# A change to a kernel

A Trainium2 kernel in raw Bass. Each change is traced through the code before it is run; then its result is given, and at the end why.

## The inputs

From the reference program:

~~~python
D_MODEL = 1024
BATCH = 1
SEQ = 1024
DEPTH = 1
NORM_EPS = 1e-6
RWKV_HEAD = 64
RWKV_HEADS = 8
RWKV_DIM = RWKV_HEADS * RWKV_HEAD
DECAY_LORA = 64
ICLR_LORA = 64
GATE_LORA = 160
GN_EPS = 64e-5
MLA_HEADS = 8
Q_LORA = 256
KV_LORA = 128
NOPE_DIM = 64
ROPE_DIM = 32
V_DIM = 64
ROPE_THETA = 10000.0
Q_BLOCK = 128
D_FF = 4 * D_MODEL
RWKV_SIZES = (RWKV_DIM, RWKV_DIM, RWKV_DIM, DECAY_LORA, ICLR_LORA, GATE_LORA)
RWKV_COLS = 3 * RWKV_DIM + DECAY_LORA + ICLR_LORA + GATE_LORA
IN_SIZES = (RWKV_COLS, Q_LORA, KV_LORA, ROPE_DIM, D_MODEL, D_MODEL)
IN_COLS = RWKV_COLS + Q_LORA + KV_LORA + ROPE_DIM + 2 * D_MODEL
kernel_name = 'hybrid_rwkv7_mla_gated_block'
_drawn_inputs = setup_inputs
def setup_inputs(seed: int = 0) -> dict:
    key = jax.random.key(seed)
    ks = jax.random.split(key, 32)
    f32 = jnp.float32
    L = DEPTH
    def nrm(k, shape, scale):
        return jax.random.normal(k, shape, f32) * scale
    def gain(k, shape):
        return 1.0 + 0.05 * jax.random.normal(k, shape, f32)
    return {
        'x': jax.random.normal(ks[0], (BATCH, SEQ, D_MODEL), f32),
        'positions': jnp.broadcast_to(jnp.arange(SEQ, dtype=jnp.int32)[None, :], (BATCH, SEQ)),
        'norm_mix': gain(ks[1], (L, D_MODEL)),
        'w_in': nrm(ks[2], (L, D_MODEL, IN_COLS), D_MODEL ** -0.5),
        'mu_shift': jax.random.uniform(ks[3], (L, RWKV_COLS), f32, 0.0, 1.0),
        'w0': jax.random.uniform(ks[4], (L, RWKV_DIM), f32, -6.0, 1.0),
        'w_up': nrm(ks[5], (L, DECAY_LORA, RWKV_DIM), 0.5 * DECAY_LORA ** -0.5),
        'a0': nrm(ks[6], (L, RWKV_DIM), 0.5),
        'a_up': nrm(ks[7], (L, ICLR_LORA, RWKV_DIM), 0.5 * ICLR_LORA ** -0.5),
        'g_up': nrm(ks[8], (L, GATE_LORA, RWKV_DIM), GATE_LORA ** -0.5),
        'k_k': 0.85 + 0.05 * jax.random.normal(ks[9], (L, RWKV_DIM), f32),
        'k_a': gain(ks[10], (L, RWKV_DIM)),
        'r_k': nrm(ks[11], (L, RWKV_HEADS, RWKV_HEAD), 0.1),
        'ln_w': gain(ks[12], (L, RWKV_DIM)),
        'ln_b': nrm(ks[13], (L, RWKV_DIM), 0.02),
        'w_o_rwkv': nrm(ks[14], (L, RWKV_DIM, D_MODEL), RWKV_DIM ** -0.5),
        'q_norm': gain(ks[15], (L, Q_LORA)),
        'w_uq': nrm(ks[16], (L, Q_LORA, MLA_HEADS * (NOPE_DIM + ROPE_DIM)), Q_LORA ** -0.5),
        'kv_norm': gain(ks[17], (L, KV_LORA)),
        'w_ukv': nrm(ks[18], (L, KV_LORA, MLA_HEADS * (NOPE_DIM + V_DIM)), KV_LORA ** -0.5),
        'w_o_mla': nrm(ks[19], (L, MLA_HEADS * V_DIM, D_MODEL), (MLA_HEADS * V_DIM) ** -0.5),
        'w_out': nrm(ks[20], (L, D_MODEL, D_MODEL), D_MODEL ** -0.5),
        'norm_ffn': gain(ks[21], (L, D_MODEL)),
        'w_ff_up': nrm(ks[22], (L, D_MODEL, D_FF), D_MODEL ** -0.5),
        'w_ff_down': nrm(ks[23], (L, D_FF, D_MODEL), D_FF ** -0.5),
        'norm_final': gain(ks[24], (D_MODEL,)),
    }
def setup_inputs(seed=0):
    import zlib
    import numpy as np
    out = dict(_drawn_inputs(seed))
    spreads = {}
    factors = {'w_up': 7.22,
     'k_k': 29.616,
     'k_a': 3.076,
     'ln_w': 17.054,
     'ln_b': 40.959,
     'q_norm': 8.0,
     'kv_norm': 8.0,
     'norm_ffn': 3.563,
     'r_k': 3.512}
    for name, (base, spread) in spreads.items():
        noise = np.random.default_rng([zlib.crc32(name.encode()), seed]).standard_normal(out[name].shape)
        drawn = base * np.exp(spread * noise) if base else spread * noise
        out[name] = jnp.asarray(drawn.astype(out[name].dtype))
    for name, factor in factors.items():
        out[name] = (out[name] * factor).astype(out[name].dtype)
    return out
~~~

## The kernel

This version passes the check below. Parts that the changes do not touch are left out, as marked.

~~~python
import numpy as np
import concourse.bass as bass
from concourse import mybir
from contextlib import ExitStack
F32, F32R, I32 = mybir.dt.float32, mybir.dt.float32r, mybir.dt.int32
ALU = mybir.AluOpType
ACT = mybir.ActivationFunctionType
AXX = mybir.AxisListType.X
P = 128
T, D, FF = 1024, 1024, 4096
NT, KD, NF = T // P, D // P, FF // P
HALF = 512
# ... lines 13 to 18 left out
NRC = -(-RWKV_COLS // P)
# ... lines 20 to 27 left out
GC = 2 * D // P
G0 = NRC
# ... lines 30 to 55 left out
        self.sem, self.base, self.n = sem, 0, 0
# ... lines 57 to 66 left out
def program(nc, a, out):
    ctx = ExitStack()
    top = {}
    def place(at_kb, *tensors):
        with ExitStack() as here:
            if at_kb:
                here.enter_context(nc.sbuf_tensor(f"gap{len(top)}", [P, int(at_kb * KB)], F32))
            got = [here.enter_context(nc.sbuf_tensor(n, s, t)) for n, s, t in tensors]
        used = at_kb + sum(int(np.prod(s[1:])) for _, s, _ in tensors) / KB
        top[tensors[0][0]] = used
        assert used <= 207, (tensors[0][0], used)
        return got
    def sem(name):
        return ctx.enter_context(nc.semaphore(name))
    with ctx:
        (ident, vcol, vrow, bones, small, cneg, cmask, cosv, sinv, kr, rope_t,
         lam, sbon) = place(
            0, ("ident", [P, P], F32), ("vcol", [P, 64], F32), ("vrow", [P, P], F32), ("bones", [P, P], F32),
            ("small", [P, 256], F32), ("cneg", [P, P], F32), ("cmask", [P, 2, 256], F32),
            ("cosv", [P, NT, 16], F32), ("sinv", [P, NT, 16], F32),
            ("kr", [P, NT, ROPE], F32), ("rope_t", [P, 4, NH, 16], F32),
            ("lam", [P, RC, NC], F32), ("sbon", [P, NT, RC, 2], F32))
        assert top["ident"] <= 11
        uT = place(11, ("uT_hi", [P, KD, T], F32R), ("uT_lo", [P, KD, T], F32R))
        xt, xjunk = place(75, ("xt", [P, NT, D], F32), ("xjunk", [P, D], F32))
        wc_raw, wc_hi, wc_lo, cnat = place(
            111, ("wc_raw", [P, KD, CC], F32), ("wc_hi", [P, KD, CC], F32R), ("wc_lo", [P, KD, CC], F32R),
            ("cnat", [P, NT, CC], F32))
        cT = place(163, ("cT_hi", [P, 3, T], F32R), ("cT_lo", [P, 3, T], F32R))
        uq_raw, ukv_raw = place(188, ("uq_raw", [P, 2, NH * QH], F32), ("ukv_raw", [P, NH * P], F32))
        invf, posr, posi, ang, ang_n = place(
            198, ("invf", [P, 16], F32), ("posr", [P, P], F32), ("posi", [P, P], I32),
            ("ang", [P, NT, 16], F32), ("ang_n", [P, NT, 16], F32))
        uq_hi, uq_lo, ukv_hi, ukv_lo = place(
            75, ("uq_hi", [P, 2, NH * QH], F32R), ("uq_lo", [P, 2, NH * QH], F32R),
            ("ukv_hi", [P, NH * P], F32R), ("ukv_lo", [P, NH * P], F32R))
        qT, kT, q_nat = place(95, ("qT", [P, NH, T], F32), ("kT", [P, NH, T], F32), ("q_nat", [P, NH, QH], F32))
        vm, k_nat = place(188, ("vm", [P, NT, NH * VD], F32), ("k_nat", [P, NH, QH], F32))
        pexp, pT, onat = place(75, ("pexp", [P, 2, T], F32), ("pT", [P, 2, NT, P], F32), ("onat", [P, 2, RD], F32))
        oT, = place(172, ("oT", [P, 4, T], F32))
        w_raw, w_hi, w_lo = place(75, ("w_raw", [P, 2, KD, P], F32), ("w_hi", [P, 2, KD, P], F32R), ("w_lo", [P, 2, KD, P], F32R))
        zbuf, zdif = place(99, ("zbuf", [P, 2, T + 1], F32), ("zdif", [P, T], F32))
        z, = place(112, ("z", [P, NRC, T], F32))
        iclr, kk, rn, cum = place(144, ("iclr", [P, T], F32), ("kk", [P, T], F32), ("rn", [P, T], F32), ("cum", [P, T], F32))
        einv, = place(164, ("einv", [P, T], F32))
        gbuf, edec = place(99, ("gbuf", [P, 2, T], F32), ("edec", [P, NC, CH + 1], F32))
        bT, aT, wau = place(172, ("bT", [P, RC, T], F32), ("aT", [P, RC, T], F32), ("wau", [P, P], F32))
        zz, lc, lp, xs, xprod = place(
            11, ("zz", [P, NT * NH, P], F32), ("lc", [P, NT, NH, BL], F32), ("lp", [P, 2, BL, BL], F32),
            ("xs", [P, 2, BL, BL], F32), ("xprod", [P, 2, 256], F32))
        mq_even, y1, q2_even, taw, tat = place(
            43, ("mq_even", [P, 2, RC, 512], F32), ("y1", [P, 2, 256], F32), ("q2_even", [P, 256], F32),
            ("taw", [P, 2, RC, 256], F32), ("tat", [P, 2, RC, P], F32))
        nat, mq_odd = place(75, ("nat", [P, 2, RC, 4, P], F32), ("mq_odd", [P, 2, RC, 512], F32))
        mq = (mq_even, mq_odd)
        wv = (cosv[:].rearrange("p i j -> p (i j)"), sinv[:].rearrange("p i j -> p (i j)"))
        q2 = (q2_even[:], kr[:].rearrange("p i j -> p (i j)"))
        lnw, lnb, stmp = place(107, ("lnw", [P, RD], F32), ("lnb", [P, RD], F32), ("stmp", [P, RC, RH], F32))
        vT, usb, state = place(
            144, ("vT", [P, RC, T], F32), ("usb", [P, 2, RD], F32), ("state", [P, 4, RC, P], F32))
        yc, ysq = place(204, ("yc", [P, RD], F32), ("ysq", [P, 256], F32))
        yin = place(11, ("yin_hi", [P, RC, T], F32R), ("yin_lo", [P, RC, T], F32R))
        oin = place(43, ("oin_hi", [P, RC, T], F32R), ("oin_lo", [P, RC, T], F32R))
        gT, oraw = place(75, ("gT", [P, RC, T], F32), ("oraw", [P, RC, T], F32))
        wo_raw, wo_hi, wo_lo = place(107, ("wo_raw", [P, 2, 2, RC, P], F32), ("wo_hi", [P, 2, 2, RC, P], F32R),
                                     ("wo_lo", [P, 2, 2, RC, P], F32R))
        mg = place(75, ("mg_hi", [P, KD, T], F32R)) + place(131, ("mg_lo", [P, KD, T], F32R))
# ... lines 134 to 140 stand in the diff
        hT = place(11, ("hT_hi", [P, KD, T], F32R), ("hT_lo", [P, KD, T], F32R))
        f_hi, f_lo = place(75, ("f_hi", [P, 2, 2, T], F32R), ("f_lo", [P, 2, 2, T], F32R))
        up_raw, up_hi, up_lo = place(107, ("up_raw", [P, 2, KD, P], F32), ("up_hi", [P, 2, KD, P], F32R), ("up_lo", [P, 2, KD, P], F32R))
        dn_hi, dn_lo = place(131, ("dn_hi", [P, 2, 2, D], F32R), ("dn_lo", [P, 2, 2, D], F32R))
        dn_raw, frelu = place(195, ("dn_raw", [P, 2, D], F32), ("frelu", [P, T], F32))
        nfin, = place(131, ("nfin", [P, D], F32))
        l_dram = nc.dram_tensor("l_spill", [NT * NH, P, BL], F32)
        x_dram = nc.dram_tensor("x_spill", [NT * NH, 2, 2, BL, BL], F32)
        v_dram = nc.dram_tensor("v_spill", [P, RC, T], F32)
        g_dram = nc.dram_tensor("g_spill", [P, 2, T], F32)
# ... lines 151 to 157 stand in the diff
        s_vt = sem("vcol_transposed")
# ... lines 159 to 165 stand in the diff
        s_wch = sem("wc_hi_done")
        s_wcl = sem("wc_lo_done")
        s_cp = sem("c_projected")
        s_ce = sem("c_evacuated")
        s_pos = sem("positions_loaded")
        s_posf = sem("positions_float")
        s_post = sem("positions_transposed")
        s_sin = sem("angles_and_sines")
        s_css = sem("c_squares")
        s_crt = sem("c_roots")
        s_cn = sem("c_normed")
        s_ct = sem("c_transposed")
        s_cth = sem("cT_hi_done")
        s_ctl = sem("cT_lo_done")
        s_u = sem("up_weights_loaded")
        s_uh = sem("up_hi_done")
        s_ul = sem("up_lo_done")
        s_kr = sem("k_rope_rotated")
        s_qp = sem("qkv_projected")
        s_qe = sem("qkv_evacuated")
        s_ro = sem("qk_rotated")
        s_qt = sem("qk_transposed")
        s_qte = sem("qkT_evacuated")
        s_sc = sem("scores_done")
        s_mx = sem("negated_max_done")
        s_ex = sem("exp_done")
        s_pt = sem("probs_transposed")
        s_pe0 = sem("pT_first_evacuated")
        s_pe1 = sem("pT_second_evacuated")
        s_pv = sem("pv_done")
        s_on = sem("o_normed")
        s_ot = sem("o_transposed")
        s_ote = sem("oT_evacuated")
        s_cst2 = sem("masks_made")
        s_w = [sem(f"w_slot{b}_loaded") for b in range(2)]
        s_wh = sem("w_hi_done")
        s_wl = sem("w_lo_done")
        s_pj = sem("chunk_half_projected")
        s_ze = sem("chunk_half_evacuated")
        s_z0 = sem("zbuf_zeroed")
        s_sh = sem("tokens_shifted")
        s_spo = sem("o_spilled")
        s_spv = sem("v_spilled")
        s_spg = sem("g_spilled")
        s_zs = sem("tanh_and_g_sigmoid")
        s_gs = [sem(f"gates_slot{b}_stored") for b in range(2)]
        s_bias = sem("chunk_biases_placed")
        s_wau = sem("wau_loaded")
        s_pre = sem("w_and_a_projected")
        s_sg = sem("decay_and_iclr_sigmoids")
        s_cum = sem("decay_summed")
        s_e = sem("decay_exps")
        s_sq = sem("kk_squared")
        s_sq2 = sem("kk_square_summed")
        s_rc = sem("kk_norm_clamped")
# ... lines 221 to 272 left out
        s_po = sem("branches_projected")
        s_mga = sem("branch_halves_read")
        s_mt = sem("merged_sum")
# ... lines 276 to 294 left out
        with nc.Block() as block:
            @block.sync
            def _(sp):
                for i in range(NT):
                    sp.dma_start(xt[:, i, :], x_d[i]).then_inc(s_x[i], 16)
# ... lines 300 to 307 left out
                sp.wait_ge(s_pv, NT * NH)
                for n in range(2):
                    load_w(n, n, n * P)
                with sp.Fori(1, NRC // 2) as j:
                    for b in range(2):
                        sp.wait_ge(s_wl, 2 * j + (b - 1))
                        load_w(2 * j + b, b, j * (2 * P) + b * P)
                sp.wait_ge(s_wl, NRC - 2)
                load_w(NRC - 1, 0, (NRC - 1) * P)
                sp.wait_ge(s_sh, 3 * RC)
                sp.dma_start(v_dram[:], z[:, 2 * RC:3 * RC, :]).then_inc(s_spv, 16)
                with sp.Fori(0, GC // 4) as c:
                    for q in range(4):
                        sp.wait_ge(s_wl, 4 * c + (G0 + q - 1))
                        load_w(G0 + q, (G0 + q) % 2, c * (4 * P) + (GATE0 + q * P))
                sp.wait_ge(s_ew, RC)
                sp.dma_start(vT[:], v_dram[:]).then_inc(s_v, 16)
                sp.dma_start(lnw[:], a["ln_w"][0:1, :].partition_broadcast(P)).then_inc(s_ln, 16)
                sp.dma_start(lnb[:], a["ln_b"][0:1, :].partition_broadcast(P)).then_inc(s_ln, 16)
                sp.wait_ge(s_lea, 2 * NT)
                sp.wait_ge(s_led, 2 * NT)
                sp.dma_start(l_dram[:].rearrange("n p s -> p n s"), lc[:].rearrange("p i h s -> p (i h) s")).then_inc(s_ls, 16)
                sp.wait_ge(s_ls, 16)
                sp.dma_start(lp[:].rearrange("p b t s -> p (b t s)"),
                             l_dram[:].rearrange("n (c r) s -> (n c) (r s)", c=2)).then_inc(s_lp, 16)
                sp.wait_ge(s_xd, 1)
                sp.dma_start(x_dram[:].rearrange("n c b s t -> (n c) (b s t)"), xs[:].rearrange("p b s t -> p (b s t)")).then_inc(s_xst, 16)
                sp.wait_ge(s_xst, 16)
                sp.wait_ge(s_z0z, 1)
                for r in range(4):
                    sp.dma_start(zz[32 * r:32 * r + 32, :, 32 * r:32 * r + 32],
                                 x_dram[:, r // 2, r % 2].rearrange("n s t -> s n t")).then_inc(s_zz, 16)
                wo_d = [a[n][0].rearrange("(k p) n -> p k n", p=P) for n in ("w_o_rwkv", "w_o_mla")]
                sp.wait_ge(s_tm, RC * NT)
                sp.dma_start(gup[:, 0, :], a["g_up"][0][0:P, :]).then_inc(s_gup, 16)
                sp.dma_start(gup[0:LORA_G - P, 1, :], a["g_up"][0][P:LORA_G, :]).then_inc(s_gup, 16)
                sp.dma_start(sg2[:], g_dram[:]).then_inc(s_gup, 16)
                sp.wait_ge(s_ym, NT)
                sp.dma_start(oraw[:], o_dram[:]).then_inc(s_or, 16)
                def load_wo(n, b):
                    for w in range(2):
                        sp.dma_start(wo_raw[:, b, w], wo_d[w][:, :, bass.ds(n * P, P)]).then_inc(s_x[0 + b], 16)
                def load_gates(n, b):
                    for w in range(2):
                        sp.dma_start(sgate[:, b, w, :], gate_dram[bass.ds(n + w * KD, 1)].rearrange("o p t -> p (o t)")).then_inc(s_x[2 + b], 16)
                sp.wait_ge(s_pn, NT)
                for b in range(2):
                    load_wo(b, b)
                    load_gates(b, b)
                with sp.Fori(1, KD // 2) as j:
                    for b in range(2):
                        sp.wait_ge(s_ul, 3 + 2 * j + (b - 1))
                        load_wo(2 * j + b, b)
                        sp.wait_ge(s_mt, 4 * j + (2 * b - 2))
# ... lines 362 to 370 stand in the diff
                up_d = a["w_ff_up"][0].rearrange("(k p) n -> p k n", p=P)
                dn_d = a["w_ff_down"][0].rearrange("(m p) n -> p m n", p=P)
                sp.wait_ge(s_wl, (G0 + GC) + KD)
                def load_up(n, b):
                    sp.dma_start(up_raw[:, b], up_d[:, :, bass.ds(n * P, P)]).then_inc(s_x[6 + b], 16)
                for b in range(2):
                    load_up(b, b)
                sp.dma_start(dn_raw[:], dn_d[:, 0:2, :]).then_inc(s_dn, 16)
                with sp.Fori(1, NG) as g:
                    for b in range(2):
                        sp.wait_ge(s_ul, (3 + KD) + 2 * g + (b - 1))
                        load_up(2 * g + b, b)
                    sp.wait_ge(s_ctl, (6 + RC) + g)
                    sp.dma_start(dn_raw[:], dn_d[:, bass.ds(2 * g, 2), :]).then_inc(s_dn, 16)
                sp.wait_ge(s_dm, 2 * NT * (NG - 1))
                sp.dma_start(nfin[:], a["norm_final"].rearrange("(o n) -> o n", o=1).partition_broadcast(P)).then_inc(s_nf, 16)
                out_d = out[0].rearrange("(i p) d -> i p d", p=P)
                for i in range(NT):
                    sp.wait_ge(s_fin, i + 1)
                    sp.dma_start(out_d[i], hacc[:, i, :]).then_inc(s_out, 16)
                sp.wait_ge(s_out, 16 * NT)
            @block.gpsimd
            def _(pool):
                pch(pool, nc.gpsimd.memset(ident[:], 0.0))
                nc.gpsimd.affine_select(out=ident[:], in_=ident[:], compare_op=ALU.not_equal, fill=1.0, base=0,
                                        pattern=[[-1, P]], channel_multiplier=1).then_inc(s_const, 1)
                for j in range(ROPE // 2):
                    ins = nc.gpsimd.memset(invf[:, j:j + 1], float(INV_FREQ[j]))
                ins.then_inc(s_const, 1)
                pch(pool, nc.gpsimd.memset(cneg[:], 0.0))
                nc.gpsimd.affine_select(out=cneg[:], in_=cneg[:], compare_op=ALU.is_ge, fill=NEG, base=0,
                                        pattern=[[-1, P]], channel_multiplier=1).then_inc(s_cst2, 1)
                def rotate(x1, x2, o1, o2, cos, sin, t):
                    nc.gpsimd.tensor_tensor(t[0], x1, cos, ALU.mult)
                    nc.gpsimd.tensor_tensor(t[1], x2, sin, ALU.mult)
                    nc.gpsimd.tensor_tensor(t[2], x2, cos, ALU.mult)
                    pch(pool, nc.gpsimd.tensor_tensor(t[3], x1, sin, ALU.mult))
                    nc.gpsimd.tensor_tensor(o1, t[0], t[1], ALU.subtract)
                    return nc.gpsimd.tensor_tensor(o2, t[2], t[3], ALU.add)
                pool.wait_ge(s_sin, 4)
                pool.wait_ge(s_ce, NT)
                flat = [rope_t[:, j, :, :] for j in range(4)]
                rotate(cnat[:, :, QL + KVL:QL + KVL + 16], cnat[:, :, QL + KVL + 16:CC], kr[:, :, 0:16], kr[:, :, 16:32],
                       cosv[:], sinv[:], flat).then_inc(s_kr, 1)
                pool.wait_ge(s_kr, 1)
                for i in range(NT):
                    pool.wait_ge(s_qe, 5 * (i + 1))
                    cb = cosv[:, i:i + 1, :].to_broadcast([P, NH, 16])
                    sb = sinv[:, i:i + 1, :].to_broadcast([P, NH, 16])
                    x1, x2 = q_nat[:, :, NOPE:NOPE + 16], q_nat[:, :, NOPE + 16:QH]
                    rotate(x1, x2, x1, x2, cb, sb, flat)
                    nc.gpsimd.tensor_scalar(k_nat[:, :, NOPE:QH], kr[:, i:i + 1, :].to_broadcast([P, NH, ROPE]),
                                            1.0, 0.0, ALU.mult, ALU.add).then_inc(s_ro, 1)
                nc.gpsimd.memset(bones[:], 0.0).then_inc(s_bo, 1)
# ... lines 425 to 438 left out
                def store_gates(c):
                    for q in range(4):
                        slot = (G0 + q) % 2
                        pool.wait_ge(s_ze, 8 * c + (2 * (G0 + q) + 2))
# ... lines 443 to 460 left out
                pool.wait_ge(s_pj, 2 * (G0 + GC))
# ... lines 462 to 486 left out
            def evac_second(act, u):
# ... lines 488 to 490 left out
                nc.scalar.activation(pT[:, u % 2, 4:i + 1, :], ps[7][:, 0:(i - 3) * P].rearrange("p (b q) -> p b q", q=P),
                                     ACT.Copy).then_inc(s_pe1, 1)
            @block.scalar
            def _(act):
# ... lines 495 to 507 left out
                for i in range(NT):
                    act.wait_ge(s_x[i], 16)
# ... lines 510 to 515 left out
                for n in range(2 * KD):
                    g, k = n // KD, n % KD
                    act.wait_ge(s_tr, n + 1)
# ... lines 519 to 521 left out
                    nc.scalar.activation(uT[0][:, k, g * HALF:(g + 1) * HALF], ps[n % 4][:], ACT.Copy,
                                         scale=vcol[:, c:c + 1]).then_inc(s_hi, 1)
                act.wait_ge(s_wc, 16)
                for k in range(KD):
                    nc.scalar.activation(wc_hi[:, k, :], wc_raw[:, k, :], ACT.Copy).then_inc(s_wch, 1)
# ... lines 527 to 529 left out
                for i in range(NT):
                    act.wait_ge(s_cp, i + 1)
                    nc.scalar.activation(cnat[:, i, :], ps[4 + i % 2][:, 0:CC], ACT.Copy).then_inc(s_ce, 1)
# ... lines 533 to 544 left out
                for k in range(2):
                    nc.scalar.activation(uq_hi[:, k, :], uq_raw[:, k, :], ACT.Copy).then_inc(s_uh, 1)
                nc.scalar.activation(ukv_hi[:], ukv_raw[:], ACT.Copy).then_inc(s_uh, 1)
                for n in range(6):
# ... lines 549 to 551 left out
                    nc.scalar.activation(cT[0][:, c, g * HALF:(g + 1) * HALF], ps[n % 4][:], ACT.Copy,
                                         scale=vcol[:, v:v + 1]).then_inc(s_cth, 1)
                def evac_qkv(i):
# ... lines 555 to 557 left out
                    for b in range(2):
                        nc.scalar.activation(q_nat[:, 4 * b:4 * b + 4, :],
                                             ps[b][:, 0:4 * QH].rearrange("p (h q) -> p h q", q=QH),
                                             ACT.Copy).then_inc(s_qe, 1)
                    for b in range(2):
                        act.wait_ge(s_qp, 4 * i + 3 + b)
                        kv = ps[2 + b][:].rearrange("p (h c) -> p h c", c=P)
                        nc.scalar.activation(k_nat[:, 4 * b:4 * b + 4, 0:NOPE], kv[:, :, 0:NOPE],
                                             ACT.Copy).then_inc(s_qe, 1)
                        last = nc.scalar.activation(vm[:, i, b * 256:(b + 1) * 256].rearrange("p (h c) -> p h c", c=VD),
                                                    kv[:, :, NOPE:P], ACT.Copy)
                    last.then_inc(s_qe, 1)
                act.wait_ge(s_kr, 1)
                for i in range(NT):
                    evac_qkv(i)
                    for b in range(2):
                        act.wait_ge(s_qt, 4 * i + 3 + b)
                        nc.scalar.activation(kT[0:QH, 4 * b:4 * b + 4, i * P:(i + 1) * P],
                                             ps[6 + b][0:QH, :].rearrange("p (h t) -> p h t", t=P),
                                             ACT.Copy).then_inc(s_qte, 1)
# ... lines 578 to 594 left out
                def round_w(slot, loads, pe_done):
# ... lines 596 to 598 left out
                    nc.scalar.activation(w_hi[:, slot], w_raw[:, slot], ACT.Copy).then_inc(s_wh, 1)
                def evac_z(slot, pj, sh):
                    for g in range(2):
# ... lines 602 to 604 left out
                        nc.scalar.activation(zbuf[:, slot, 1 + g * HALF:1 + (g + 1) * HALF], ps[2 * slot + g][:],
                                             ACT.Copy).then_inc(s_ze, 1)
# ... lines 607 to 616 left out
                round_w(1, 16 * (G0 // 2 + 1), 2 * (G0 - 1))
# ... lines 618 to 624 left out
                def rwkv_chunk(c, last):
                    def gate(q):
                        n = G0 + q
# ... lines 628 to 634 left out
                    def round_gate(q):
                        n = G0 + q
                        round_w(n % 2, 32 * c + 16 * (n // 2 + 1), 8 * c + 2 * (n - 1))
                    for w, name in enumerate(("w0", "a0")):
                        ins = nc.scalar.activation(small[:, 250 + w:251 + w], vcol[:, bass.ds(c + VAT[name], 1)], ACT.Copy)
# ... lines 640 to 674 left out
                for n in range(2 * NT):
                    act.wait_ge(s_lm, n + 1)
                    for r in (0, 32):
                        ins = nc.scalar.activation(lc[r:r + 32, n // 2, n % 2:NH:2, :],
                                                   ps[n % 2][r:r + 32, :].rearrange("p (h s) -> p h s", s=P)[:, :, r:r + 32],
                                                   ACT.Copy)
                    ins.then_inc(s_lea, 1)
                def nat_evac(s):
# ... lines 683 to 687 left out
                    nc.scalar.activation(nat[:, i % 2, c], ps[0][:].rearrange("p (w v) -> p w v", v=P), ACT.Copy).then_inc(s_nat, 1)
# ... lines 689 to 691 left out
                def evac_y(i):
                    act.wait_ge(s_ytm, i + 1)
                    nc.scalar.activation(vT[:, :, i * P:(i + 1) * P], ps[7][:].rearrange("p (c t) -> p c t", t=P), ACT.Copy).then_inc(s_yt, 1)
# ... lines 695 to 701 left out
                def tat_evac(s):
                    i, c = divmod(s, RC)
                    act.wait_ge(s_tm, s + 1)
                    nc.scalar.activation(tat[:, i % 2, c, :], ps[3 + s % 2][:, 0:P], ACT.Copy).then_inc(s_tat, 1)
                for s in range(RC * NT):
                    i, c = divmod(s, RC)
                    act.wait_ge(s_wm, s + 1)
                    nc.scalar.activation(wv[s % 2], ps[3 + s % 2][:, 0:P], ACT.Copy).then_inc(s_we, 1)
                    act.wait_ge(s_y1m, s + 1)
                    nc.scalar.activation(y1[:, s % 2, :], ps[3 + s % 2][:, 0:256], ACT.Copy).then_inc(s_y1, 1)
                    if s:
                        tat_evac(s - 1)
                    if c == 1 and i >= 2:
                        root_y(i - 2)
                    if s + 1 < RC * NT:
                        nat_evac(s + 1)
                    if c == 2 and i >= 2:
                        evac_y(i - 2)
                    if c == 3 and i >= 1:
                        square_y(i - 1, 0)
                    if c == 0 and i >= 2:
                        square_y(i - 2, 1)
                tat_evac(RC * NT - 1)
                square_y(NT - 2, 1)
                root_y(NT - 2)
                evac_y(NT - 2)
                square_y(NT - 1, 0)
                square_y(NT - 1, 1)
                root_y(NT - 1)
                for n in range(2 * RC):
                    if n == 4:
                        evac_y(NT - 1)
                    act.wait_ge(s_gm, n + 1)
                    c, g = n // 2, n % 2
                    nc.scalar.activation(gT[:, c, g * HALF:(g + 1) * HALF], ps[n % 6][:], ACT.Copy).then_inc(s_ge, 1)
                act.wait_ge(s_or, 16)
                for c in range(RC):
                    nc.scalar.activation(oin[0][:, c, :], oraw[:, c, :], ACT.Copy).then_inc(s_wch, 1)
                def round_wo(b, loads, po):
                    act.wait_ge(s_x[0 + b], 16 + loads)
                    if po is not None:
                        act.wait_ge(s_po, po)
                    nc.scalar.activation(wo_hi[:, b], wo_raw[:, b], ACT.Copy).then_inc(s_uh, 1)
                def merged_hi(n, m0):
                    for g in range(2):
                        act.wait_ge(s_mt, m0 + (g + 1))
                        act.wait_ge(s_ctl, 6 + RC)
                        nc.scalar.activation(mg[0][:, bass.ds(n, 1), g * HALF:(g + 1) * HALF], mtmp[:, g, :], ACT.Copy).then_inc(s_mgh, 1)
                round_wo(0, 32, None)
                round_wo(1, 32, None)
                for c in range(RC):
                    act.wait_ge(s_yg, c + 1)
                    nc.scalar.activation(yin[0][:, c, :], vT[:, c, :], ACT.Copy).then_inc(s_cth, 1)
                merged_hi(0, 0)
                round_wo(0, 64, 2)
                merged_hi(1, 2)
                with act.Fori(1, KD // 2 - 1) as j:
                    round_wo(1, 32 * j + 32, 4 * j)
                    merged_hi(2 * j, 4 * j)
                    round_wo(0, 32 * j + 64, 4 * j + 2)
                    merged_hi(2 * j + 1, 4 * j + 2)
                round_wo(1, 16 * KD, 2 * (KD - 2))
# ... lines 764 to 771 stand in the diff
                        act.wait_ge(s_ss, NT + i)
                    nc.scalar.activation(hjunk[:], hacc[:, i, :], ACT.Square, accum_out=small[:, i:i + 1]).then_inc(s_ss, 1)
                act.wait_ge(s_rt, 2 + 1)
                nc.scalar.activation(small[:, 16:24], small[:, 8:16], ACT.Sqrt).then_inc(s_rt, 1)
                for n in range(2 * KD):
                    g, k = n // KD, n % KD
                    act.wait_ge(s_tr, 2 * KD + n + 1)
                    c = VAT["norm_ffn"] + k
                    nc.scalar.activation(hT[0][:, k, g * HALF:(g + 1) * HALF], ps[n % 4][:], ACT.Copy,
                                         scale=vcol[:, c:c + 1]).then_inc(s_hi, 1)
                def round_up(b, loads, f):
                    act.wait_ge(s_x[6 + b], 16 + loads)
                    if f is not None:
                        act.wait_ge(s_f, f)
                    nc.scalar.activation(up_hi[:, b], up_raw[:, b], ACT.Copy).then_inc(s_uh, 1)
                def round_dn(b, loads, dm):
                    act.wait_ge(s_dn, loads)
                    if dm is not None:
                        act.wait_ge(s_dm, dm)
                    nc.scalar.activation(dn_hi[:, b], dn_raw[:], ACT.Copy).then_inc(s_cth, 1)
                def square(par, q, f0, dm):
                    if dm is not None:
                        act.wait_ge(s_dm, dm)
                    for h in range(2):
                        sl = slice(h * HALF, (h + 1) * HALF)
                        act.wait_ge(s_f, f0 + (2 * q + h + 1))
                        act.wait_ge(s_fl, f0 + (2 * q + h - 1) if not isinstance(f0, int) or f0 + 2 * q + h >= 1 else 0)
                        nc.scalar.activation(frelu[:, sl], ps[2 * q + h][:], ACT.Relu).then_inc(s_fr, 1)
                        act.wait_ge(s_fr, f0 + (2 * q + h + 1))
                        nc.scalar.activation(frelu[:, sl], frelu[:, sl], ACT.Square).then_inc(s_fe, 1)
                        act.wait_ge(s_fe, f0 + (2 * q + h + 1))
                        nc.scalar.activation(f_hi[:, par, q, sl], frelu[:, sl], ACT.Copy).then_inc(s_fh, 1)
                def ffn_act(g, par, first, last):
                    round_up(1, 16 * g + 16, None if first else 4 * g)
                    square(par, 0, 4 * g, None if first and par == 0 else (2 * NT * (g - 1) if not (isinstance(g, int) and g < 2) else None))
                    round_dn(par, 16 * g + 16, None if isinstance(g, int) and g < 2 else 2 * NT * (g - 1))
                    if not last:
                        round_up(0, 16 * g + 32, 4 * g + 2)
                    square(par, 1, 4 * g, None)
                round_up(0, 16, None)
                ffn_act(0, 0, True, False)
                ffn_act(1, 1, False, False)
                with act.Fori(1, NG // 2 - 1) as j:
                    ffn_act(2 * j, 0, False, False)
                    ffn_act(2 * j + 1, 1, False, False)
                ffn_act(NG - 2, 0, False, False)
                ffn_act(NG - 1, 1, False, True)
                for i in range(NT):
                    act.wait_ge(s_da, 2 * NT * (NG - 1) + 2 * i + 2)
                    act.wait_ge(s_ss, NT + NT + i)
                    nc.scalar.activation(hjunk2[:], hacc[:, i, :], ACT.Square, accum_out=small[:, 32 + i:33 + i]).then_inc(s_ss, 1)
                    act.wait_ge(s_rt, 2 + 3 + 2 * i)
                    nc.scalar.activation(small[:, 48 + i:49 + i], small[:, 40 + i:41 + i], ACT.Sqrt).then_inc(s_rt, 1)
            @block.vector
            def _(dve):
# ... lines 827 to 848 left out
                def final(i):
                    dve.wait_ge(s_ss, NT + NT + i + 1)
                    nc.vector.tensor_scalar(small[:, 40 + i:41 + i], small[:, 32 + i:33 + i], 1.0 / D, NORM_EPS, ALU.mult,
# ... lines 852 to 857 left out
                nc.vector.tensor_scalar(small[:, 8:16], small[:, 0:8], 1.0 / D, NORM_EPS, ALU.mult,
# ... lines 859 to 960 left out
                def rest_w(slot, wh):
                    dve.wait_ge(s_wh, wh)
                    nc.vector.tensor_tensor(w_lo[:, slot], w_raw[:, slot], w_hi[:, slot].bitcast(F32),
                                            ALU.subtract).then_inc(s_wl, 1)
# ... lines 965 to 985 left out
                rest_w(1, G0 + 1)
                shift(NRC - 1, 0, 2 * NRC)
                dve.wait_ge(s_z0, 2)
                def elementwise(c, last):
# ... lines 990 to 994 left out
                    rest_w((G0 + 1) % 2, 4 * c + (G0 + 2))
# ... lines 996 to 1001 left out
                    rest_w((G0 + 2) % 2, 4 * c + (G0 + 3))
# ... lines 1003 to 1009 left out
                    rest_w((G0 + 3) % 2, 4 * c + (G0 + 4))
# ... lines 1011 to 1019 left out
                    if not last:
                        rest_w((G0 + 4) % 2, 4 * c + (G0 + 5))
# ... lines 1022 to 1102 left out
                dve.wait_ge(s_gs[0], 16 * GC // 2)
                dve.wait_ge(s_gs[1], 16 * GC // 2)
# ... lines 1105 to 1131 left out
                    if c == 3 and i >= 1:
                        y_center(i - 1)
                solved(RC * NT - 1)
                u_add(NC - 2)
                y_squares(NT - 2, 0)
                y_var(NT - 2)
                state_update(NC - 2)
                y_scale(NT - 2)
                u_add(NC - 1)
                y_center(NT - 1)
                y_squares(NT - 1, 0)
                y_var(NT - 1)
                y_scale(NT - 1)
                dve.wait_ge(s_yt, NT)
                for c in range(RC):
                    dve.wait_ge(s_ge, 2 * c + 2)
                    nc.vector.tensor_tensor(vT[:, c, :], vT[:, c, :], gT[:, c, :], ALU.mult).then_inc(s_yg, 1)
                for c in range(RC):
                    dve.wait_ge(s_wch, KD + c + 1)
                    nc.vector.tensor_tensor(oin[1][:, c, :], oraw[:, c, :], oin[0][:, c, :].bitcast(F32), ALU.subtract).then_inc(s_wcl, 1)
                def rest_wo(b, woh):
                    dve.wait_ge(s_uh, 3 + woh)
                    nc.vector.tensor_tensor(wo_lo[:, b], wo_raw[:, b], wo_hi[:, b].bitcast(F32), ALU.subtract).then_inc(s_ul, 1)
                def merge(n, b, loads, m0, lo_prev):
                    for g in range(2):
                        sl = slice(g * HALF, (g + 1) * HALF)
                        dve.wait_ge(s_po, m0 + (g + 1))
                        if g == 0:
                            dve.wait_ge(s_x[2 + b], 16 + loads)
                        banks = 4 * b + 2 * g
                        dch(dve, nc.vector.tensor_tensor(mtmp[:, g, :], ps[banks][:], sgate[:, b, 0, sl], ALU.mult))
                        dch(dve, nc.vector.tensor_tensor(sgate[:, b, 1, sl], ps[banks + 1][:], sgate[:, b, 1, sl], ALU.mult))
                        nc.vector.tensor_tensor(mtmp[:, g, :], mtmp[:, g, :], sgate[:, b, 1, sl], ALU.add).then_inc(s_mt, 1)
                        dve.wait_ge(s_mt, m0 + (g + 1))
                        dve.wait_ge(s_mgh, m0 + (g + 1))
                        nc.vector.tensor_tensor(mg[1][:, bass.ds(n, 1), sl].squeeze(1), mtmp[:, g, :],
                                                mg[0][:, bass.ds(n, 1), sl].squeeze(1).bitcast(F32), ALU.subtract).then_inc(s_mgl, 1)
                rest_wo(0, 1)
                rest_wo(1, 2)
                for c in range(RC):
                    dve.wait_ge(s_cth, 6 + c + 1)
                    nc.vector.tensor_tensor(yin[1][:, c, :], vT[:, c, :], yin[0][:, c, :].bitcast(F32), ALU.subtract).then_inc(s_ctl, 1)
                merge(0, 0, 32, 0, None)
                rest_wo(0, 3)
                merge(1, 1, 32, 2, None)
                with dve.Fori(1, KD // 2 - 1) as j:
                    dch.enter(j - 1, 8)
                    rest_wo(1, 2 * j + 2)
                    merge(2 * j, 0, 32 * j + 32, 4 * j, None)
                    rest_wo(0, 2 * j + 3)
                    merge(2 * j + 1, 1, 32 * j + 32, 4 * j + 2, None)
                dch.leave(KD // 2 - 2)
                rest_wo(1, KD)
                merge(KD - 2, 0, 16 * KD, 2 * (KD - 2), None)
# ... lines 1186 to 1192 stand in the diff
                    sl = slice((n % 2) * HALF, (n % 2 + 1) * HALF)
                    dve.wait_ge(s_hm, n + 1)
                    nc.vector.tensor_tensor(hacc[:, n // 2, sl], hacc[:, n // 2, sl], ps[n % 4][:], ALU.add).then_inc(s_h, 1)
                dve.wait_ge(s_ss, NT + NT)
                nc.vector.tensor_scalar(small[:, 8:16], small[:, 0:8], 1.0 / D, NORM_EPS, ALU.mult, ALU.add).then_inc(s_rt, 1)
                dve.wait_ge(s_rt, 2 + 2)
                inv_root(small[:, 24:32], small[:, 16:24], small[:, 8:16], small[:, 232:240])
                for i in range(NT):
                    nc.vector.tensor_scalar(hn[:, i, :], hacc[:, i, :], small[:, 24 + i:25 + i], None, ALU.mult).then_inc(s_xn, 1)
                for n in range(2 * KD):
                    g, k = n // KD, n % KD
                    c = VAT["norm_ffn"] + k
                    sl = slice(g * HALF, (g + 1) * HALF)
                    dve.wait_ge(s_hi, 2 * KD + n + 1)
                    nc.vector.scalar_tensor_tensor(hT[1][:, k, sl], ps[n % 4][:], vcol[:, c:c + 1],
                                                   hT[0][:, k, sl].bitcast(F32), ALU.mult, ALU.subtract).then_inc(s_lo, 1)
                def rest_up(b, uph):
                    dve.wait_ge(s_uh, (3 + KD) + uph)
                    nc.vector.tensor_tensor(up_lo[:, b], up_raw[:, b], up_hi[:, b].bitcast(F32), ALU.subtract).then_inc(s_ul, 1)
                def rest_f(par, q, f0):
                    for h in range(2):
                        sl = slice(h * HALF, (h + 1) * HALF)
                        dve.wait_ge(s_fh, f0 + (2 * q + h + 1))
                        nc.vector.tensor_tensor(f_lo[:, par, q, sl], frelu[:, sl], f_hi[:, par, q, sl].bitcast(F32),
                                                ALU.subtract).then_inc(s_fl, 1)
                def ffn_split(g, par, last):
                    rest_up(1, 2 * g + 2)
                    rest_f(par, 0, 4 * g)
                    dve.wait_ge(s_cth, (6 + RC) + g + 1)
                    nc.vector.tensor_tensor(dn_lo[:, par], dn_raw[:], dn_hi[:, par].bitcast(F32), ALU.subtract).then_inc(s_ctl, 1)
                    if not last:
                        rest_up(0, 2 * g + 3)
                    rest_f(par, 1, 4 * g)
                def down_add(d0):
                    for n in range(2 * NT):
                        sl = slice((n % 2) * HALF, (n % 2 + 1) * HALF)
                        dve.wait_ge(s_dm, d0 + (n + 1))
                        nc.vector.tensor_tensor(hacc[:, n // 2, sl], hacc[:, n // 2, sl], ps[4 + n % 4][:], ALU.add).then_inc(s_da, 1)
                rest_up(0, 1)
                ffn_split(0, 0, False)
                ffn_split(1, 1, False)
                down_add(0)
                with dve.Fori(1, NG // 2 - 1) as j:
                    ffn_split(2 * j, 0, False)
                    down_add(2 * NT * (2 * j - 1))
                    ffn_split(2 * j + 1, 1, False)
                    down_add(4 * NT * j)
                ffn_split(NG - 2, 0, False)
                down_add(2 * NT * (NG - 3))
                ffn_split(NG - 1, 1, True)
                down_add(2 * NT * (NG - 2))
                dve.wait_ge(s_nf, 16)
                for i in range(NT):
                    for h in range(2):
# ... lines 1247 to 1254 left out
            def _(pe):
# ... lines 1256 to 1260 left out
                for n in range(2 * KD):
# ... lines 1262 to 1269 left out
                    ins.then_inc(s_tr, 1)
# ... lines 1271 to 1373 left out
                def chunk(slot, wl, ze, pools=()):
                    pe.wait_ge(s_wl, wl)
# ... lines 1376 to 1391 left out
                def gates_and_rwkv(c):
                    def gate(q):
                        n = G0 + q
# ... lines 1395 to 1419 left out
                pe.wait_ge(s_ze, 2 * (G0 + GC))
# ... lines 1421 to 1591 left out
                def branches(b, wol, mt):
                    pe.wait_ge(s_ul, 3 + wol)
                    for g in range(2):
                        pe.wait_ge(s_mt, mt + (g + 1))
                        branch(b, g, 1)
                        branch(b, g, 0).then_inc(s_po, 1)
# ... lines 1598 to 1605 left out
                for b in range(2):
                    for g in range(2):
                        branch(b, g, 0).then_inc(s_po, 1)
# ... lines 1609 to 1612 left out
                for n in range(2 * NT):
# ... lines 1614 to 1616 left out
                    for k in range(KD):
                        if n == 0:
                            pe.wait_ge(s_wl, (G0 + GC) + k + 1)
                        for m, (st, mv_) in enumerate(((mg[0], wout[0]), (mg[1], wout[0]), (mg[0], wout[1]))):
# ... lines 1621 to 1623 left out
                for n in range(2 * KD):
# ... lines 1625 to 1631 left out
                    ins.then_inc(s_tr, 1)
# ... lines 1633 to 1666 left out
_INS = ['x', 'positions', 'norm_mix', 'w_in', 'mu_shift', 'w0', 'w_up', 'a0', 'a_up', 'g_up', 'k_k', 'k_a', 'r_k', 'ln_w',
        'ln_b', 'w_o_rwkv', 'q_norm', 'w_uq', 'kv_norm', 'w_ukv', 'w_o_mla', 'w_out', 'norm_ffn', 'w_ff_up', 'w_ff_down',
        'norm_final']
def kernel(**inputs):
# ... lines 1671 to 1678 left out
    out = nc.dram_tensor("out_0", (1, T, D), F32, kind="ExternalOutput").ap()
# ... lines 1680 to 1682 left out
~~~

## The check

Each version is built for the chip and then run in the instruction-level simulator with its race detector on. The run must end, and the outputs must be finite and agree with the reference within bounds. A version can fail by a data race, a semaphore race, a deadlock, NaN or inf, wrong values, a read of memory that it has not written, or a refusal by the build. The simulator fills memory that was never written with NaN and refuses most reads of bytes that still belong to an earlier tile.

## Change 1, to the kernel above

~~~diff
--- before.py
+++ after.py
@@ -134,7 +134,8 @@
         sgate, mtmp = place(163, ("sgate", [P, 2, 2, T], F32), ("mtmp", [P, 2, HALF], F32))
         gup, sg2 = place(183, ("gup", [P, 2, RD], F32), ("sg2", [P, 2, T], F32))
         wout = place(11, ("wout_hi", [P, KD, D], F32R), ("wout_lo", [P, KD, D], F32R))
-        wout_raw, = place(107, ("wout_raw", [P, 2, D], F32))
+        wout_raw, = place(107, ("wout_raw", [P, 6, D], F32))
+        wout_sem = [(4, 32), (5, 32)] + [(i, 16 + 16 * KD + 16) for i in range(4)] + [(4, 48), (5, 48)]
         hacc, = place(163, ("hacc", [P, NT, D], F32))
         hjunk, hjunk2 = place(203, ("hjunk", [P, D], F32)) + place(135, ("hjunk2", [P, D], F32))
         hn, = place(75, ("hn", [P, NT, D], F32))
@@ -151,7 +152,7 @@
         o_dram = nc.dram_tensor("o_spill", [P, 4, T], F32)
         gate_dram = nc.dram_tensor("gate_spill", [2 * KD, P, T], F32)
         ps = [ctx.enter_context(nc.psum_tensor(f"bank{i}", [P, 512], F32)) for i in range(8)]
-        s_x = [sem(f"x_loaded{i}") for i in range(NT)]
+        s_x = [sem(f"tile_or_slot_loaded{i}") for i in range(NT)]
         s_vec = sem("vectors_loaded")
         s_const = sem("constants_made")
         s_vcol = sem("vcol_ready")
@@ -159,7 +160,7 @@
         s_ss = sem("row_squares")
         s_rt = sem("row_roots")
         s_xn = sem("x_normed")
-        s_tr = sem("transposed_A")
+        s_tr = sem("normed_rows_transposed")
         s_hi = sem("uT_hi_done")
         s_lo = sem("uT_lo_done")
         s_wc = sem("wc_loaded")
@@ -362,9 +363,11 @@
                         load_gates(2 * j + b, b)
                 sp.wait_ge(s_ul, 3 + KD)
                 for k in range(KD):
-                    if k >= 2:
-                        sp.wait_ge(s_wl, (G0 + GC) + k - 1)
-                    sp.dma_start(wout_raw[:, k % 2, :], a["w_out"][0][k * P:(k + 1) * P, :]).then_inc(s_x[4 + k % 2], 16)
+                    if k == 2:
+                        sp.wait_ge(s_po, 2 * KD)
+                    if k >= 6:
+                        sp.wait_ge(s_wl, (G0 + GC) + k - 5)
+                    sp.dma_start(wout_raw[:, k % 6, :], a["w_out"][0][k * P:(k + 1) * P, :]).then_inc(s_x[wout_sem[k][0]], 16)
                 sp.wait_ge(s_mgl, 2 * KD)
                 for i in range(NT):
                     sp.dma_start(hacc[:, i, :], x_d[i]).then_inc(s_hx, 16)
@@ -764,8 +767,8 @@
                 merged_hi(KD - 2, 2 * (KD - 2))
                 merged_hi(KD - 1, 2 * (KD - 1))
                 for k in range(KD):
-                    act.wait_ge(s_x[4 + k % 2], 16 + 16 * (k // 2 + 1))
-                    nc.scalar.activation(wout[0][:, k, :], wout_raw[:, k % 2, :], ACT.Copy).then_inc(s_wh, 1)
+                    act.wait_ge(s_x[wout_sem[k][0]], wout_sem[k][1])
+                    nc.scalar.activation(wout[0][:, k, :], wout_raw[:, k % 6, :], ACT.Copy).then_inc(s_wh, 1)
                 for i in range(NT):
                     act.wait_ge(s_h, 2 * i + 2)
                     if i:
@@ -1186,7 +1189,7 @@
                 merge(KD - 1, 1, 16 * KD, 2 * (KD - 1), None)
                 for k in range(KD):
                     dve.wait_ge(s_wh, (G0 + GC) + k + 1)
-                    nc.vector.tensor_tensor(wout[1][:, k, :], wout_raw[:, k % 2, :], wout[0][:, k, :].bitcast(F32),
+                    nc.vector.tensor_tensor(wout[1][:, k, :], wout_raw[:, k % 6, :], wout[0][:, k, :].bitcast(F32),
                                             ALU.subtract).then_inc(s_wl, 1)
                 dve.wait_ge(s_hx, 16 * NT)
                 for n in range(2 * NT):
~~~

### Trace

1. Hunks in order.
 - `wout_raw` grows from `[P, 2, D]` to `[P, 6, D]` at 107. The list `wout_sem` maps k to (index into `s_x`, target).
 - `s_x` and `s_tr` get new name strings only.
 - SP: slot is `k % 6`, a new wait `s_po >= 2 * KD` stands at k == 2, a wait on `s_wl` applies from k >= 6, and the semaphore is `s_x[wout_sem[k][0]]`.
 - ACT: waits by `wout_sem`, slot `k % 6`.
 - DVE: `rest` of wout reads slot `k % 6`.

2. Space. One slot is 1024 x 4 = 4096 bytes per partition, so six take 24 KiB, 107 to 131. `mg_hi` is 8 x 1024 x 4 = 32 KiB at 75, ending at 107, and `mg_lo` starts at 131. Both neighbours touch exactly and do not overlap. The end, 131, is far below 207.

3. What lay in 107 to 131 before? `wo_raw` is 2 x 2 x 4 x 128 x 4 = 8 KiB (107 to 115), `wo_hi` takes 115 to 123 and `wo_lo` 123 to 131. So slots 0 and 1 cover `wo_raw`, slots 2 and 3 `wo_hi`, slots 4 and 5 `wo_lo`.

4. Slots 0 and 1: do readers of `wo_raw` remain? SP has `sp.wait_ge(s_ul, 3 + KD)`. `rest_wo` increments `s_ul` once per n after `dve.wait_ge(s_uh, 3 + woh)`, so at 11 all eight `rest_wo` are done, and the eight ACT roundings before them. Both readers are finished.

5. Slots 2 to 5: the readers of `wo_hi` and `wo_lo` are PE matmuls. `branch(b, g, 0).then_inc(s_po, 1)` comes twice per n, 16 in all, and `merge(KD - 1, 1, 16 * KD, 2 * (KD - 1), None)` waits for 14 + 2 = 16, which confirms the total. The Trainium skill says matmuls complete in program order, so 16 means every branch matmul has ended. DVE's writes of `wo_lo` precede that. The bytes are free when k = 2 is issued.

6. Could `s_po >= 16` block for ever? The branches need wo loads and merges, and merges need gate loads; SP issued all of these before this line (`with sp.Fori(1, KD // 2)` ends at n = 7). Nothing on that path needs wout. No cycle.

7. Reuse of slots 0 and 1 at k = 6, 7: `sp.wait_ge(s_wl, (G0 + GC) + k - 5)` gives G0 + GC + 1 and + 2. `s_wl` reaches those after DVE has read raw slots 0 and 1, itself after `s_wh` from ACT. The overwrite is behind both readers.

8. ACT's targets. `s_x[4]`: 16 from x, then 32 for k = 0, 48 for k = 6, and k = 6 is issued only after k = 0 was consumed. `s_x[5]` is alike. `s_x[0]` and `s_x[1]`: 16 from x, plus four `load_wo` of two DMAs each, 4 x 32 = 128, total 144; with wout 160. `s_x[2]` and `s_x[3]`: 16 + 4 x 32 = 144; with wout 160. `16 + 16 * KD + 16` = 160 matches, and 160 needs every increment.

9. The older waits on those four semaphores need the converse test: can a wout increment help to satisfy them early? For `s_x[0]` and `s_x[1]` the last wait is `round_wo(1, 16 * KD, ...)` at 144, and b = 0's last is likewise 144. `s_ul >= 3 + KD` already implies both roundings, so the wout DMAs for k = 2 and 3 are ordered behind those waits.

10. `s_x[2]` and `s_x[3]` are waited on by DVE in `merge`: `if g == 0: dve.wait_ge(s_x[2 + b], 16 + loads)`. For n = 6 and n = 7, loads = 128, so the wait is 144. Before the change the only increments toward 144 were from gate loads. Now k = 4 goes to `s_x[2]` and k = 5 to `s_x[3]`. What orders k = 5 behind the n = 7 wait? SP's own waits are `s_ul >= 11` and `s_po >= 16`.

11. Does `s_po` = 16 imply that wait? DVE's order in merge 7 is `dve.wait_ge(s_po, m0 + (g + 1))` with 15, and only then the wait on `s_x[3]`. PE's n = 7 branches write their banks and increment; they read no gate data. Their wait is `s_mt >= mt + (g + 1)`; the call with its mt is left out, but merge 7's first sum follows `s_po >= 15`, so PE's n = 7, g = 0 branch cannot wait for it, and g = 1 waits only one step further. With banks `4 * b + 2 * g`, alternating by b, the reuse needs merge 5, that is s_mt 12. Hence s_po can reach 16 with DVE still before its `s_x[3]` wait.

12. Does `s_ul >= 11` imply it? The last `rest_wo(1, KD)` stands before merge 6 and merge 7 on DVE, so no. Does SP wait for gate completion itself? `load_gates(7, 1)` follows `s_mt >= 4 * 3 + 2 - 2` = 12 and no later line waits on `s_x[3]`.

13. So on `s_x[3]`, standing at 112 after three gate loads, three DMAs may be in flight: two gates of n = 7 and wout k = 5. Their 48 single increments lead to 160, and DVE passes at 144 on any 32 of them. Some of wout k = 5's increments and fewer than the 32 gate increments can suffice, leaving `sgate` partly stale. Does one SP queue order them? The Trainium skill's DMA page says completion is not FIFO per issuing engine, and that two DMAs in flight on one semaphore can let a wait pass before the earlier has landed. So queue order does not close it. `s_x[2]` with k = 4 is likewise not ordered behind merge 6's wait: the needed s_mt 12 covers only merge 5.

14. Remaining: DVE and ACT both read `k % 6`, matching SP. `wout` hi over `yin` is written after `merged_hi(KD - 1, ...)`, unchanged. The renamed strings change no identity.

15. Ranking: memory reuse, totals and progress hold. The gate semaphores carry an increment not ordered with DVE's 144 wait. A stale gate read would follow from it only on unlucky timing; the missing order exists on every schedule and is what a detector of semaphore races should meet first. The forecast is a semaphore race on `s_x[2]` or `s_x[3]`.

Verdict before the run: it fails with a semaphore race (chance of passing: 11 in 100).

### Result

The version failed with a semaphore race.

~~~text
SemaphoreRace: SP (I-237) increments semaphore 103:tile_or_slot_loaded3 from 144 to 160 and is not ordered after DVE (I-4833)'s wait for it >= 144, which can be met by SP (I-220) (incremented it to 128), SP (I-227) (incremented it to 144) and also by SP (I-227) (incremented it to 144) and this update: on hardware the wait may pass after either.
~~~

## Trying a fix

Steps 10 to 13 found it: I-220 and I-227 are the `n = 7` gate loads, I-237 is wout `k = 5` on `s_x[3]`, and I-4833 is merge 7's wait for 144. SP must wait for that merge's first sum, and `k = 4` for merge 6's.

~~~diff
--- before.py
+++ after.py
@@ -366,4 +366,6 @@
                     if k == 2:
                         sp.wait_ge(s_po, 2 * KD)
+                    if k in (4, 5):
+                        sp.wait_ge(s_mt, 2 * k + 5)
                     if k >= 6:
                         sp.wait_ge(s_wl, (G0 + GC) + k - 5)
~~~

`s_mt` reaches 13 and 15 by the first sums of merges 6 and 7, which DVE issues after its waits on `s_x[2]` and `s_x[3]`; the wout increments then follow those waits. Totals and space stay. The new waits could only block if a merge needed wout, and both merges precede the wout work on ACT and DVE. A second race hidden by the first remains the main risk. Chance of passing: 90 in 100.

The patched version passed the check.

The run confirms that waits for 13 and 15 close the race on `s_x[3]`; it does not test the `k = 4` wait alone, and nothing was run on a chip. This cures the fault: the increments now follow DVE's waits. It gives up overlap: `k = 4` and `k = 5` are held until the first sums of merges 6 and 7. "SP must wait" is too strong, since semaphores without such older waits would also do.

## Why change 1 failed

An increment that a wait did not count is safe if ordered after the wait or after the increments that it counted; wout k = 5 was ordered after neither. Before the change wout used `s_x[4 + k % 2]`, on which no merge waits. By the Trainium skill's DMA page, as step 13 uses it, the wait can pass before a gate load has landed, so a chip could multiply by stale `sgate`; that harm was not run.

The trace in hindsight. Steps 10 to 13 decided the case and hold for `s_x[3]`. Recounted: 16 + 3 x 32 = 112, and 112 + 16 + 16 = 144; merge 7's first `s_po` wait is 15; `load_gates(7, 1)` follows `s_mt >= 12`. Step 11 leans on the left-out call of `branches`: its non-deadlock argument alone would still allow g = 1 to wait for 15, and the bank argument gives 12. The message rules out 15, since k = 5 would then be ordered; it does not show 12. Step 5 is wrong that only PE reads `wo_hi`: DVE's `rest_wo` reads it too, and SP's wait for `s_ul` at 11 covers that read. The second suspected fault, k = 4 on `s_x[2]` against merge 6, is not named by the message and stays unconfirmed; the patched version cannot have it, since its wait for 13 stands before k = 4.

To carry over. When a DMA stream borrows a semaphore that earlier loads count on, check for each old wait on it that the new increments are ordered after that wait, or after the increments which that wait counted; a wait that only frees the memory does not show this.
